# A change to a kernel

A Trainium2 kernel in Tile for eight cores. Each change is traced through the code before it is run; then its result is given, and at the end why.

## The inputs

From the reference program:

~~~python
D_MODEL = 1024
BATCH = 1
SEQ = 512
DEPTH = 1
GRID_W = 64
CTX_LEN = 256
EPS = 1e-6
MLA_HEADS = 8
MLA_NOPE = 64
MLA_ROPE = 32
MLA_V_HEAD = 64
MLA_Q_LORA = 384
MLA_KV_LORA = 256
MLA_WIDTH = MLA_HEADS * MLA_V_HEAD
MLA_SCALE = (MLA_NOPE + MLA_ROPE) ** -0.5
ROPE_AXIS_DIM = MLA_ROPE // 2
ROPE_THETA = 10000.0
Q_BLOCK = 128
GLA_HEADS = 4
GLA_HEAD_K = 128
GLA_HEAD_V = 128
GLA_KEY = GLA_HEADS * GLA_HEAD_K
GLA_VALUE = GLA_HEADS * GLA_HEAD_V
GLA_QSCALE = GLA_HEAD_K ** -0.5
GATE_RANK = 16
GATE_NORM = 16.0
GLA_CHUNK = 64
D_FF = 2816
CONV_W = 3
IN_SPLITS = (MLA_Q_LORA, MLA_KV_LORA, MLA_ROPE, GLA_KEY, GLA_KEY, GLA_VALUE, GLA_VALUE, 2 * GATE_RANK, 2 * D_MODEL)
IN_COLS = sum(IN_SPLITS)
kernel_name = "hybrid_mla_gla_convglu_dit"
~~~

## The kernel

This version passes the check below. Parts that the changes do not touch are left out, as marked.

~~~python
import numpy as np
import ml_dtypes
from concourse import mybir
import concourse.bass as bass
BF = mybir.dt.bfloat16
F32 = mybir.dt.float32
FR = mybir.dt.float32r
ACT = mybir.ActivationFunctionType
ALU = mybir.AluOpType
AX = mybir.AxisListType
# ... lines 11 to 19 stand in the diff
    return np.asarray(a, dtype=np.float32).astype(ml_dtypes.bfloat16)
def _consts():
    ident = np.eye(128, dtype=np.float32)
    blk = np.kron(np.eye(2), np.ones((64, 64)))
    per_dir = []
    s = np.arange(128)
    for d in range(2):
# ... lines 27 to 29 left out
        swap = ident
        tot = np.zeros((128, 2))
        tot[:64, 0] = 1
        tot[64:, 1] = 1
        par = np.zeros((128, 2))
        par[:, d] = 1
        per_dir.append(np.concatenate([L / 16, U / 16, L, swap, tot / 16, par], axis=1))
    cdir = _bf(np.stack(per_dir))
    t = np.arange(512)
    row, col = (t // 64).astype(np.float64), (t % 64).astype(np.float64)
    inv = 10000.0 ** (-np.arange(0, 16, 2) / 16.0)
    ar, ac = row[:, None] * inv, col[:, None] * inv
    ang = np.concatenate([ar, ar, ac, ac], axis=1)
    tq = np.concatenate([np.cos(ang).T, np.sin(ang).T], axis=0)
    tk = np.zeros((8, 64, 96))
    for r in range(8):
        tk[r, :, :64] = tq[:, 64 * r:64 * r + 64]
        tk[r, :32, 64:] = 1.0
    return _bf(ident), cdir, tq.astype(np.float32), tk.astype(np.float32)
def kernel(tc, ins, outs):
    nc = tc.nc
    out = outs[0]
    V, S, P, T, SY = nc.vector, nc.scalar, nc.gpsimd, nc.tensor, nc.sync
    ident_np, cdir_np, tq_np, tk_np = _consts()
    ident_d = nc.inline_tensor(ident_np, name="c_ident")
    cdir_d = nc.inline_tensor(cdir_np, name="c_dir")
    tq_d = nc.inline_tensor(tq_np, name="c_tq")
# ... lines 57 to 62 stand in the diff
    x, ctx = ins["x"][0], ins["ctx"][0]
    w_in, w_ada = ins["w_in"][0], ins["w_ada"][0]
    from contextlib import ExitStack
    with ExitStack() as es:
        sb = es.enter_context(tc.sbuf_pool(name="sb", bufs=1))
        wk = es.enter_context(tc.sbuf_pool(name="wk", bufs=2))
# ... lines 69 to 78 stand in the diff
            keep = name in PERSIST or pools["cur"] is None
            return (sb if keep else pools["cur"]).tile(list(shape), dt, name=name, tag=ALIAS.get(name, name))
        SYNC = mybir.DependencyInfo(mybir.DependencyClass.Sync, mybir.DependencyReason.DATA)
        def after(inst, name):
            tc.add_manual_dep(inst.ins, name, SYNC, reason="queue order")
        chain = []
        def ld(dst, src, depth=0, eng=None):
            i = (eng or SY).dma_start(out=dst, in_=src)
            if depth and len(chain) >= depth:
                after(i, chain[-depth].ins.name)
            chain.append(i)
            return i
        wada_v = w_ada.rearrange("(p k) c -> p k c", k=8)
# ... lines 92 to 98 stand in the diff
        ld(brow[:, 0:256], ins["b_ada"][:, bass.ds(pid * 256, 256)], eng=S)
        xo = T_([96, 1024], "xo")
# ... lines 101 to 107 stand in the diff
        vof = {}
# ... lines 109 to 130 stand in the diff
        ld(wgl[:], win_v[:, :, bass.ds(dr * 16 + 2720, 16)], DEP)
        ld(wkv[:, :, 0:128], win_v[:, :, bass.ds(gh * 128 + 1184, 128)], DEP)
        ld(wq[:], win_v[:, :, bass.ds(gh * 128 + 672, 128)], DEP)
        wdec = T_([17, 128], "wdec")
        ld(wdec[0:16, :], ins["gla_w_decay"][0][bass.ds(dr, 1), :, bass.ds(gh * 128, 128)].rearrange("a r c -> (a r) c"), DEP)
        ld(wdec[16:17, :], ins["gla_b_decay"][0][bass.ds(dr, 1), bass.ds(gh * 128, 128)], DEP)
        cdir = T_([128, 516], "cdir")
        ld(cdir[:], cdir_d[bass.ds(dr, 1), :, :].rearrange("a p c -> p (a c)"), DEP)
        Lc, Uc, Mk = (cdir[:, i * 128:(i + 1) * 128] for i in range(3))
        tot, par = cdir[:, 512:514], cdir[:, 514:516]
        ld(wkv[:, :, 128:256], win_v[:, :, bass.ds(gh * 128 + 1696, 128)], DEP)
        wuq = T_([128, 3, 128], "wuq")
        ld(wuq[:, :, 0:96], ins["w_uq"][0].rearrange("(k p) c -> p k c", p=128)[:, :, bass.ds(pid * 96, 96)], DEP)
        wuk = T_([128, 2, 128], "wuk")
        ld(wuk[:], ins["w_ukv"][0].rearrange("(k p) c -> p k c", p=128)[:, :, bass.ds(pid * 128, 128)], DEP)
        tq = T_([128, 512], "tq", F32)
        ld(tq[64:128, :], tq_d[:, :], DEP)
        wgt = T_([128, 3, 8, 128], "wgt")
        for g, c0 in enumerate((pid * 128 + 2752, pid * 128 + 3776, gh * 128 + 2208)):
            ld(wgt[:, g, :, :], win_v[:, :, bass.ds(c0, 128)], DEP)
        cw = T_([10, 352], "cw")
        ld(cw[0:9, :], ins["conv_w"][0].rearrange("a b c -> (a b) c")[:, bass.ds(pid * 352, 352)], DEP)
        ld(cw[9:10, :], ins["conv_b"][:, bass.ds(pid * 352, 352)], DEP)
        ld(brow[:, 256:768], ins["b_ada"][:, bass.ds(pid * 512 + 2048, 512)], DEP)
        wa2 = T_([128, 8, 512], "wa2")
        for q in range(2):
            ld(wa2[:, q * 4:q * 4 + 4, :], wada_v[:, q * 4:q * 4 + 4, bass.ds(pid * 512 + 2048, 512)], DEP)
        wbg = T_([128, 4, 1024], "wbg")
        wbm = T_([128, 4, 1024], "wbm")
        wo = T_([128, 8, 1024], "wo")
        for t, nm, nk in ((wbg, "w_br_gla", 4), (wbm, "w_br_mla", 4), (wo, "w_out", 8)):
            v = ins[nm][0].rearrange("(k p) c -> p k c", p=128)
            for q in range(0, nk, 2):
                ld(t[:, q:q + 2, :], v[:, q:q + 2, :], DEP)
        wup_v = ins["w_up"][0].rearrange("(k p) c -> p k c", p=128)
        wug = T_([128, 8, 352], "wug")
        wuv = T_([128, 8, 352], "wuv")
        for t, c0 in ((wug, 2816), (wuv, 0)):
            for q in range(2):
                ld(t[:, q * 4:q * 4 + 4, :], wup_v[:, q * 4:q * 4 + 4, bass.ds(pid * 352 + c0, 352)], DEP)
        wd = T_([128, 3, 1024], "wd")
# ... lines 172 to 177 stand in the diff
        epst = sb.tile([128, 1], F32, name="epst")
        V.memset(epst[:], EPS)
        def rsqrt(dst, src, n=128):
            S.activation(dst, src, ACT.Ln, bias=epst[0:n, :])
            S.activation(dst, dst, ACT.Exp, scale=-0.5)
        e = T_([128, 16], "silu_e", F32)
        cv = cvec[:].rearrange("p c k -> p (c k)")
        V.tensor_scalar(e[:], cv, -80.0, None, ALU.max)
        S.activation(e[:], e[:], ACT.Exp, scale=-1.0)
        V.tensor_scalar(e[:], e[:], 1.0, None, ALU.add)
        V.reciprocal(e[:], e[:])
        sc = T_([128, 2, 8], "sc")
        V.tensor_tensor(sc[:].rearrange("p c k -> p (c k)"), cv, e[:], ALU.mult)
        def mod_part(name, w, nblk, boff):
            pm = mm(f"pm_{name}", (128, nblk, 2))
# ... lines 193 to 197 left out
        def bcast(dst, src, pattern, kind):
            with tc.collective(replica_groups=G8, shared_outs=[dst], sems=1) as cc:
                (rs,) = cc.sems
                inc = cc.remote_dma_broadcast_einops(dst, src, remote_sem=rs, **{kind: pattern})
                cc.wait_inc(rs, inc, acquire=[dst])
# ... lines 203 to 220 left out
        vec = T_([128, 30], "vec", F32)
        V.tensor_copy(vec[:], pv[:])
        def vcol(nm):
            o, n = vof[nm]
            return vec[:, o:o + n]
# ... lines 226 to 234 left out
        xT = T_([128, 512], "xT")
        S.copy(xT[:], pxo[:])
        m1v = mod1[:].rearrange("p r (b c) -> p (r b) c", c=2)
        g1 = T_([128, 2, 8], "g1", F32)
        sh1 = T_([128, 2, 8], "sh1", F32)
# ... lines 240 to 252 left out
        def xstat(j0):
            for j in (j0, j0 + 1):
                junk = wk.tile([128, 1024], BF, name="junk", tag="junk", bufs=2)
                if j % 2:
                    V.scalar_tensor_tensor(junk[:], xt[j], 1.0 / 1024.0, xt[j], ALU.mult, ALU.mult, accum_out=ssq[:, j:j + 1])
                else:
                    S.activation(junk[:], xt[j], ACT.Square, scale=1.0 / 32.0, accum_out=ssq[:, j:j + 1])
            rsqrt(rs[:, j0:j0 + 2], ssq[:, j0:j0 + 2])
            for j in (j0, j0 + 1):
                V.tensor_scalar(xt[j], xt[j], rs[:, j:j + 1], None, ALU.mult)
        xstat(4)
        plr = mm("plr", (128, 480))
        for b in (3, 4, 5, 0, 1, 2):
            n = 64 if b < 3 else 96
            of = b * 64 if b < 3 else 192 + (b - 3) * 96
# ... lines 268 to 273 stand in the diff
        pss = mm("pss", (128, 160))
        for b in range(2):
# ... lines 276 to 281 stand in the diff
        kvs = T_([128, 3, 96], "kvs")
        P.memset(kvs[:, 2, :], 0.0)
        t1 = T_([128, 96], "t1", F32)
        t2 = T_([128, 96], "t2", F32)
# ... lines 286 to 291 stand in the diff
            V.scalar_tensor_tensor(qs[:, b, :], plr[:, b * 64:b * 64 + 64], vcol("q_norm_g")[:, b:b + 1], rlr[:, 0:64], ALU.mult, ALU.mult)
        kvg = T_([128, 3, 8, 96], "kvg")
# ... lines 294 to 371 stand in the diff
            P.tensor_scalar(wt[:, :, a, 0, :], wr[:, :, a, 1, :], -1.0, None, ALU.mult)
            P.tensor_copy(wt[:, :, a, 1, :], wr[:, :, a, 0, :])
        wvp = T_([128, 2, 128], "wvp")
        parf = T_([128, 2], "parf", F32)
        P.tensor_copy(parf[:], par)
        for k in range(2):
            for a in range(2):
                P.tensor_scalar(wvp[:, k, a * 64:(a + 1) * 64], wuk[:, k, 64:128], parf[:, a:a + 1], None, ALU.mult)
# ... lines 380 to 385 stand in the diff
        for k in range(3):
            T.matmul(pqq[:], wuq[:, k, :], qf[:, k, :], start=(k == 0), stop=(k == 2))
        S.copy(qa[0:64, :], pqq[0:64, :])
        u1 = T_([128, 512], "u1", F32)
        u2 = T_([128, 512], "u2", F32)
# ... lines 391 to 438 stand in the diff
            for i in range(3):
                for k in range(2):
                    T.matmul(pvv[:, i, :], kvf[:, k, (j0 + i) * 128:(j0 + i + 1) * 128], wvp[:, k, :], start=(k == 0), stop=(k == 1))
            S.copy(vp[:, j0:j0 + 3, :], pvv[:])
        puc = mm("puc", (128, 4, 128))
        pul = wide("pul", (128, 8, 128))
        for i in range(2):
            T.matmul(puc[:, 2 * i:2 * i + 2, :], kd[:, 4 + i, :], v2[:, i, :, :], start=True, stop=True)
        for c in range(2):
            h = slice(c * 64, c * 64 + 64)
            for j in range(4):
                T.matmul(pul[:, c * 4 + j, :], kd[h, j, :], vk[h, j, 128:256], start=True, stop=True)
        sth = T_([128, 8, 128], "sth", FR)
# ... lines 452 to 457 left out
        V.tensor_copy(st[:, 0, :], puc[:, bass.ds(dyn(0, 4), 1), :].rearrange("p a f -> p (a f)"))
        prev = st[:, 0, :]
        for i in range(1, 4):
            nxt = st[:, i % 2, :] if i < 3 else sth[:, bass.ds(dyn(0, 8), 1), :].rearrange("p a f -> p (a f)")
            V.scalar_tensor_tensor(nxt, prev, dec[:, bass.ds(dyn(i, 4) + 8, 1)], puc[:, bass.ds(dyn(i, 4), 1), :].rearrange("p a f -> p (a f)"), ALU.mult, ALU.add)
            prev = nxt
        for i in range(7):
# ... lines 465 to 532 stand in the diff
        ms2 = T_([128, 4], "ms2", F32)
        V.tensor_copy(ms2[:], pm2[:, :, 0])
        mod2 = T_([128, 8, 4], "mod2", F32)
# ... lines 536 to 648 stand in the diff
~~~

## The check

Each version is built for the chip and then run in the instruction-level simulator with its race detector on. The run must end, and the outputs must be finite and agree with the reference within bounds. A version can fail by a data race, a semaphore race, a deadlock, NaN or inf, wrong values, a read of memory that it has not written, or a refusal by the build. The simulator fills memory that was never written with NaN and refuses most reads of bytes that still belong to an earlier tile. Tile gives a tile its slot at its first write; tiles of one tag take their slots in the order in which the code first writes them, while other ready work may be reordered; a deadlock over slots is found when the kernel is built. The race detector takes semaphore waits and drains, with what follows from them, as order. Queue order serves between TensorE's matmuls and transposes, except in the row-tile case below; on another engine it does not order a compute instruction's write after an earlier compute instruction's read, whatever the distance. It also counts as data races, when nothing orders them, two engines on one PSUM bank and 32-partition quadrant, reads included; two matmuls from different row tiles of one tiling mode into one bank and quadrant; and two Pool instructions in which different Q7 cores both read or both write the same 16 partitions, the cores being counted from each operand's start partition. A wait on an engine's compute instruction covers its earlier compute instructions. Most reads of SBUF or PSUM bytes last written under another tensor's name are refused, padding included.

## Change 1, to the kernel above

~~~diff
--- before.py
+++ after.py
@@ -11,9 +11,9 @@
 G8 = [list(range(8))]
 EPS = 1e-6
 PERSIST = set(
-    "ident vrow xo wbm wbg wo cw cwT ones sc brow wa2 vec gr_ mlr gtr wug wuv wd xT".split()
+    "ident vrow xo wbm wbg wo cw cwT ones sc brow wa2 vec gr_ mlr gtr wug wuv wd xT gfb".split()
 )
-ALIAS = {"u1": "eb", "u2": "en"}
+ALIAS = {"pt_": "wlr", "gm": "xall"}
 def input_shard_spec():
     return {}
 def _bf(a):
@@ -57,6 +57,7 @@
     tk_d = nc.inline_tensor(tk_np, name="c_tk")
     ET = mybir.EngineType
     regs = [ET.SP, ET.Activation, ET.DVE]
+    cvec_src = (ins["c"][0], ins["c_ctx"])
     pid = nc.partition_id(engines=regs)
     dr = nc.snap(pid % 2, engines=regs)
     gh = nc.snap(pid // 2, engines=[ET.SP, ET.Activation])
@@ -69,10 +70,9 @@
         ps = es.enter_context(tc.psum_pool(name="ps", bufs=1))
         def mm(name, shape=(128, 512), dt=F32):
             return ps.tile(list(shape), dt, name=name, tag="mm", bufs=4)
-        def acc(name, shape=(128, 512), dt=F32):
-            return ps.tile(list(shape), dt, name=name, tag="acc", bufs=2)
         def wide(name, shape=(128, 1024), dt=F32):
-            return ps.tile(list(shape), dt, name=name, tag="wide", bufs=1)
+            return ps.tile(list(shape), dt, name=name, tag="wide", bufs=2)
+        es.enter_context(tc.manual_schedule(engines={ET.PE, ET.DVE, ET.Activation, ET.SP}))
         early = tc.sbuf_pool(name="early", bufs=1)
         pools = {"cur": early.__enter__()}
         def T_(shape, name, dt=BF):
@@ -92,7 +92,7 @@
         win_v = w_in.rearrange("(k p) c -> p k c", p=128)
         cvec = T_([128, 2, 8], "cvec")
         ld(cvec[:, 0, :], ins["c"][0].rearrange("(p k) -> p k", k=8))
-        ld(cvec[:, 1, :], ins["c_ctx"].rearrange("(p k) -> p k", k=8))
+        ld(cvec[:, 1, :], ins["c_ctx"].rearrange("(p k) -> p k", k=8), eng=S)
         wa1 = T_([128, 8, 256], "wa1")
         brow = T_([1, 768], "brow")
         ld(wa1[:], wada_v[:, :, bass.ds(pid * 256, 256)], eng=S)
@@ -101,7 +101,7 @@
         ld(xo[0:64, :], x[bass.ds(pid * 64, 64), :])
         ld(xo[64:96, :], ctx[bass.ds(pid * 32, 32), :])
         ident = T_([128, 128], "ident")
-        ld(ident[:], ident_d[:, :], eng=S)
+        P.dma_start(out=ident[:], in_=ident_d[:, :])
         vrow = T_([30, 128], "vrow")
         vec_src = [("norm1_g", 8), ("q_norm_g", 3), ("kv_norm_g", 2), ("norm2_g", 8), ("final_g", 8), ("gla_norm_g", 1)]
         o = 0
@@ -109,22 +109,22 @@
         for nm, n in vec_src:
             a = ins[nm]
             a = a if len(a.shape) == 1 else a[0]
-            ld(vrow[o:o + n, :], a.rearrange("(k p) -> k p", p=128))
+            P.dma_start(out=vrow[o:o + n, :], in_=a.rearrange("(k p) -> k p", p=128))
             vof[nm] = (o, n)
             o += n
         wlr = T_([128, 8, 768], "wlr")
         xall = T_([128, 6, 1024], "xall")
         xt = [xall[:, j, :] for j in range(6)]
-        DEP = 2
+        DEP = 3
         del chain[:]
         ld(wlr[:, :, 384:640], win_v[:, :, 384:640])
         ld(wlr[:, :, 704:736], win_v[:, :, 640:672])
-        ld(wlr[:, :, 0:384], win_v[:, :, 0:384], DEP)
-        tk = T_([128, 96], "tk", F32)
-        ld(tk[64:128, :], tk_d[bass.ds(pid, 1), :, :].rearrange("a p c -> (a p) c"), DEP)
+        ld(wlr[:, :, 0:384], win_v[:, :, 0:384])
         ld(xall[:, 4:6, :], ctx.rearrange("(j p) f -> p j f", p=128), DEP)
         ld(xall[:, 0:2, :], x[0:256, :].rearrange("(j p) f -> p j f", p=128), DEP)
         ld(xall[:, 2:4, :], x[256:512, :].rearrange("(j p) f -> p j f", p=128), DEP)
+        tk = T_([128, 96], "tk", F32)
+        ld(tk[64:128, :], tk_d[bass.ds(pid, 1), :, :].rearrange("a p c -> (a p) c"), DEP)
         wkv = T_([128, 8, 256], "wkv")
         wgl = T_([128, 8, 16], "wgl")
         wq = T_([128, 8, 128], "wq")
@@ -172,6 +172,9 @@
         wdn = ins["w_down"][0]
         ld(wd[:, 0:2, :], wdn[bass.ds(pid * 352, 256), :].rearrange("(k p) c -> p k c", p=128), DEP)
         ld(wd[0:96, 2, :], wdn[bass.ds(pid * 352 + 256, 96), :], DEP)
+        gfb = T_([128, 512], "gfb")
+        for i in range(2):
+            ld(gfb[i * 64:(i + 1) * 64, :], ins["final_g"][i * 512:(i + 1) * 512].partition_broadcast(64), DEP)
         S.preload_act_table_set("natural_log_exp_and_others")
         ones = T_([128, 128], "ones")
         V.memset(ones[:], 1.0)
@@ -268,6 +271,21 @@
             for k in range(8):
                 T.matmul(plr[:, of:of + n], wlr[:, k, b * 128:(b + 1) * 128], hown[:, k, 0:n], start=(k == 0), stop=False)
                 T.matmul(plr[:, of:of + n], wlr[:, k, b * 128:(b + 1) * 128], hlo[:, k, 0:n], start=False, stop=(k == 7))
+        xstat(0)
+        xstat(2)
+        hl = T_([128, 8, 512], "hl")
+        hc = T_([128, 8, 256], "hc")
+        pls = {}
+        def h_trans(k):
+            pl = mm(f"pl{k}", (128, 768), BF)
+            for j in range(6):
+                T.transpose(pl[:, j * 128:(j + 1) * 128], xt[j][:, k * 128:(k + 1) * 128], ident[:])
+            pls[k] = pl
+        def h_mod(k):
+            V.tensor_scalar(hl[:, k, :], pls[k][:, 0:512], g1[:, 0, k:k + 1], sh1[:, 0, k:k + 1], ALU.mult, ALU.add)
+            S.activation(hc[:, k, :], pls[k][:, 512:768], ACT.Identity, scale=g1[:, 1, k:k + 1], bias=sh1[:, 1, k:k + 1])
+        h_trans(0)
+        h_trans(1)
         sq = T_([128, 384], "sq")
         S.activation(sq[:, 192:384], plr[:, 192:384], ACT.Square, scale=1.0 / 16.0)
         S.activation(sq[:, 0:192], plr[:, 0:192], ACT.Square, scale=384 ** -0.5)
@@ -276,6 +294,7 @@
             T.matmul(pss[:, 64:160], ones[:], sq[:, 192 + b * 96:288 + b * 96], start=(b == 0), stop=(b == 1))
         for b in range(3):
             T.matmul(pss[:, 0:64], ones[:], sq[:, b * 64:(b + 1) * 64], start=(b == 0), stop=(b == 2))
+        h_mod(0)
         rlr = T_([128, 160], "rlr", F32)
         rsqrt(rlr[:], pss[:])
         qs = T_([128, 3, 64], "qs")
@@ -286,6 +305,7 @@
         V.tensor_tensor(t1[64:96, :], plr[64:96, 384:480], tk[64:96, :], ALU.mult)
         V.tensor_tensor(t2[64:96, :], plr[96:128, 384:480], tk[96:128, :], ALU.mult)
         V.tensor_tensor(kvs[64:96, 2, :], t1[64:96, :], t2[64:96, :], ALU.add)
+        h_mod(1)
         for b in range(2):
             V.scalar_tensor_tensor(kvs[:, b, :], plr[:, 192 + b * 96:288 + b * 96], vcol("kv_norm_g")[:, b:b + 1], rlr[:, 64:160], ALU.mult, ALU.mult)
         for b in range(3):
@@ -294,78 +314,34 @@
         bcast(kvg[:], kvs[:], "R p b f -> S p b R f", "repeat")
         qg = T_([128, 3, 8, 64], "qg")
         bcast(qg[:], qs[:], "R p b f -> S p b R f", "repeat")
-        xstat(0)
-        xstat(2)
-        hl = T_([128, 8, 512], "hl")
-        hc = T_([128, 8, 256], "hc")
-        pq = acc("pq")
-        pkT = acc("pkT")
+        pqk = wide("pqk")
+        pq, pkT = pqk[:, 0:512], pqk[:, 512:1024]
         pgl = wide("pgl", (16, 1024))
-        pls = {}
-        def h_trans(k):
-            pl = mm(f"pl{k}", (128, 512), BF)
-            pc = mm(f"pc{k}", (128, 256), BF)
-            for j in range(4):
-                T.transpose(pl[:, j * 128:(j + 1) * 128], xt[j][:, k * 128:(k + 1) * 128], ident[:])
-            for j in range(2):
-                T.transpose(pc[:, j * 128:(j + 1) * 128], xt[4 + j][:, k * 128:(k + 1) * 128], ident[:])
-            pls[k] = (pl, pc)
-        def h_mod(k):
-            pl, pc = pls[k]
-            for c, (dst, src) in enumerate(((hl[:, k, :], pl[:]), (hc[:, k, :], pc[:]))):
-                if (k + c) % 2 == 0:
-                    V.tensor_scalar(dst, src, g1[:, c, k:k + 1], sh1[:, c, k:k + 1], ALU.mult, ALU.add)
-                else:
-                    S.activation(dst, src, ACT.Identity, scale=g1[:, c, k:k + 1], bias=sh1[:, c, k:k + 1])
-        h_trans(0)
         for k in range(8):
-            h_mod(k)
-            if k < 7:
-                h_trans(k + 1)
             f = dict(start=(k == 0), stop=(k == 7))
             T.matmul(pgl[:, 0:512], wgl[:, k, :], hl[:, k, :], **f)
             T.matmul(pgl[:, 512:768], wgl[:, k, :], hc[:, k, :], **f)
-            T.matmul(pq[:], wq[:, k, :], hl[:, k, :], **f)
-            T.matmul(pkT[:], wkv[:, k, 0:128], hl[:, k, :], **f)
+            T.matmul(pq, wq[:, k, :], hl[:, k, :], **f)
+            T.matmul(pkT, wkv[:, k, 0:128], hl[:, k, :], **f)
+            if k < 6:
+                h_trans(k + 2)
+                h_mod(k + 2)
         glT = T_([32, 768], "glT")
         P.memset(glT[:], 1.0)
-        S.copy(glT[0:16, 512:768], pgl[:, 512:768])
-        V.tensor_copy(glT[0:16, 0:512], pgl[:, 0:512])
         lsg = T_([128, 6, 128], "lsg")
         ab = T_([128, 6, 128], "ab", F32)
         vk = T_([128, 6, 256], "vk")
+        dk = T_([128, 6, 128], "dk", F32)
+        dec = T_([128, 12], "dec", F32)
+        kd = T_([128, 6, 128], "kd")
         def htile(j, k):
             return hl[:, k, j * 128:(j + 1) * 128] if j < 4 else hc[:, k, (j - 4) * 128:(j - 3) * 128]
-        def decay_pair(j0):
-            pg = mm(f"pg{j0}", (128, 2, 128))
-            for i in range(2):
-                T.matmul(pg[:, i, :], glT[0:17, (j0 + i) * 128:(j0 + i + 1) * 128], wdec[:], start=True, stop=True)
-            a = ab[:, j0:j0 + 2, :]
-            S.activation(a, pg[:], ACT.Abs)
-            S.activation(a, a, ACT.Exp, scale=-1.0)
-            S.activation(a, a, ACT.Ln, bias=1.0)
-            V.scalar_tensor_tensor(lsg[:, j0:j0 + 2, :], pg[:], 0.0, a, ALU.min, ALU.subtract)
-        def kv_pair(j0):
+        def kv_pair(j0, copy):
             pk = mm(f"pk{j0}", (128, 2, 256))
             for i in range(2):
                 for k in range(8):
                     T.matmul(pk[:, i, :], htile(j0 + i, k), wkv[:, k, :], start=(k == 0), stop=(k == 7))
-            V.tensor_copy(vk[:, j0:j0 + 2, :], pk[:])
-        for j0 in (4, 0, 2):
-            decay_pair(j0)
-        pb = mm("pb")
-        for j in range(4):
-            T.matmul(pb[:, j * 128:(j + 1) * 128], lsg[:, j, :], Lc, start=True, stop=True)
-        lnq = T_([128, 1], "lnq", F32)
-        P.memset(lnq[:], float(np.log(128.0 ** -0.5)))
-        eb = T_([128, 512], "eb", F32)
-        en = T_([128, 512], "en", F32)
-        S.activation(eb[:], pb[:], ACT.Exp, bias=lnq[:])
-        S.activation(en[:], pb[:], ACT.Exp, scale=-1.0)
-        qe = T_([128, 512], "qe", FR)
-        ke = T_([128, 512], "ke", FR)
-        V.tensor_tensor(qe[:], pq[:], eb[:], ALU.mult)
-        V.tensor_tensor(ke[:], pkT[:], en[:], ALU.mult)
+            copy(vk[:, j0:j0 + 2, :], pk[:])
         wr = wuq[:, :, 64:96].rearrange("p k (a h e) -> p k a h e", a=2, h=2)
         wt = wuq[:, :, 96:128].rearrange("p k (a h e) -> p k a h e", a=2, h=2)
         for a in range(2):
@@ -380,6 +356,45 @@
         ka = T_([97, 768], "ka", FR)
         qa = T_([97, 512], "qa", FR)
         P.memset(ka[96:97, :].bitcast(F32), 1.0)
+        nm = T_([128, 4, 128], "nm")
+        P.memset(nm[:], 0.0)
+        v2 = T_([128, 2, 2, 128], "v2")
+        P.memset(v2[:], 0.0)
+        V.tensor_copy(glT[0:16, 0:512], pgl[:, 0:512])
+        S.copy(glT[0:16, 512:768], pgl[:, 512:768])
+        kv_pair(4, V.tensor_copy)
+        for c in range(2):
+            P.tensor_copy(v2[c * 64:c * 64 + 64, :, c, :], vk[c * 64:c * 64 + 64, 4:6, 128:256])
+        for j0 in (4, 0, 2):
+            pg = mm(f"pg{j0}", (128, 2, 128))
+            for i in range(2):
+                T.matmul(pg[:, i, :], glT[0:17, (j0 + i) * 128:(j0 + i + 1) * 128], wdec[:], start=True, stop=True)
+            a = ab[:, j0:j0 + 2, :]
+            S.activation(a, pg[:], ACT.Abs)
+            S.activation(a, a, ACT.Exp, scale=-1.0)
+            S.activation(a, a, ACT.Ln, bias=1.0)
+            V.scalar_tensor_tensor(lsg[:, j0:j0 + 2, :], pg[:], 0.0, a, ALU.min, ALU.subtract)
+        for j0, n in ((4, 2), (0, 4)):
+            pu = mm(f"pu{j0}", (128, n, 128))
+            for i in range(n):
+                T.matmul(pu[:, i, :], Uc, lsg[:, j0 + i, :], start=True, stop=True)
+            S.activation(dk[:, j0:j0 + n, :], pu[:], ACT.Exp)
+        pdc = mm("pdc", (128, 12))
+        for j in range(6):
+            T.matmul(pdc[:, 2 * j:2 * j + 2], lsg[:, j, :], tot, start=True, stop=True)
+        pb = mm("pb")
+        for j in range(4):
+            T.matmul(pb[:, j * 128:(j + 1) * 128], lsg[:, j, :], Lc, start=True, stop=True)
+        lnq = T_([128, 1], "lnq", F32)
+        P.memset(lnq[:], float(np.log(128.0 ** -0.5)))
+        eb = T_([128, 512], "eb", F32)
+        en = T_([128, 512], "en", F32)
+        S.activation(eb[:], pb[:], ACT.Exp, bias=lnq[:])
+        S.activation(en[:], pb[:], ACT.Exp, scale=-1.0)
+        S.activation(dec[:], pdc[:], ACT.Exp)
+        kv_pair(0, V.tensor_copy)
+        P.tensor_tensor(kd[:, 4:6, :], vk[:, 4:6, 0:128], dk[:, 4:6, :], ALU.mult)
+        P.tensor_tensor(kd[:, 0:2, :], vk[:, 0:2, 0:128], dk[:, 0:2, :], ALU.mult)
         kvf = kvg[:].rearrange("p b r f -> p b (r f)")
         qf = qg[:].rearrange("p b r f -> p b (r f)")
         pqq = mm("pqq")
@@ -391,48 +406,50 @@
         V.tensor_tensor(u1[64:96, :], pqq[64:96, :], tq[64:96, :], ALU.mult)
         V.tensor_tensor(u2[64:96, :], pqq[96:128, :], tq[96:128, :], ALU.mult)
         V.tensor_tensor(qa[64:96, :], u1[64:96, :], u2[64:96, :], ALU.add)
+        P.tensor_copy(ka[64:96, :], kvf[64:96, 2, :])
         for n0, n in ((0, 512), (512, 256)):
             pkn = mm(f"pkn{n0}", (64, n))
             for k in range(2):
                 T.matmul(pkn[:], wuk[:, k, 0:64], kvf[:, k, n0:n0 + n], start=(k == 0), stop=(k == 1))
             S.copy(ka[0:64, n0:n0 + n], pkn[:])
-        V.tensor_copy(ka[64:96, :], kvf[64:96, 2, :])
-        kv_pair(4)
-        nm = T_([128, 4, 128], "nm")
-        P.memset(nm[:], 0.0)
+        qe = T_([128, 512], "qe", FR)
+        ke = T_([128, 512], "ke", FR)
+        V.tensor_tensor(qe[:], pq, eb[:], ALU.mult)
+        V.tensor_tensor(ke[:], pkT, en[:], ALU.mult)
+        kv_pair(2, S.copy)
+        P.tensor_tensor(kd[:, 2:4, :], vk[:, 2:4, 0:128], dk[:, 2:4, :], ALU.mult)
         nmf = T_([128, 4], "nmf", F32)
-        pmr = acc("pmr")
         def row_max(j):
             pw = wide(f"pw{j}", (128, 768))
             for n0, n in ((0, 512), (512, 256)):
                 T.matmul(pw[:, n0:n0 + n], qa[0:96, j * 128:(j + 1) * 128], ka[0:96, n0:n0 + n], start=True, stop=True)
             V.reduce_max(nmf[:, j:j + 1], pw[:], axis=AX.X)
-            V.tensor_scalar(nm[:, j, 96:97], nmf[:, j:j + 1], -1.0, None, ALU.mult)
-            T.matmul(pmr[:, j * 128:(j + 1) * 128], nm[:, j, :], ident[:], start=True, stop=True)
-        v2 = T_([128, 2, 2, 128], "v2")
-        P.memset(v2[:], 0.0)
-        for c in range(2):
-            P.tensor_copy(v2[c * 64:c * 64 + 64, :, c, :], vk[c * 64:c * 64 + 64, 4:6, 128:256])
         row_max(0)
-        kv_pair(0)
-        dk = T_([128, 6, 128], "dk", F32)
-        dec = T_([128, 12], "dec", F32)
-        kd = T_([128, 6, 128], "kd")
-        for j0, n in ((4, 2), (0, 4)):
-            pu = mm(f"pu{j0}", (128, n, 128))
-            for i in range(n):
-                T.matmul(pu[:, i, :], Uc, lsg[:, j0 + i, :], start=True, stop=True)
-            S.activation(dk[:, j0:j0 + n, :], pu[:], ACT.Exp)
-        pdc = mm("pdc", (128, 12))
-        for j in range(6):
-            T.matmul(pdc[:, 2 * j:2 * j + 2], lsg[:, j, :], tot, start=True, stop=True)
-        S.activation(dec[:], pdc[:], ACT.Exp)
+        at = T_([128, 4, 128], "at")
+        pa = mm("pa")
+        for j in range(4):
+            sl = slice(j * 128, (j + 1) * 128)
+            T.matmul(pa[:, sl], ke[:, sl], qe[:, sl], start=True, stop=True)
+        V.tensor_tensor(at[:], pa[:].rearrange("p (j f) -> p j f", j=4), Mk.unsqueeze(1).to_broadcast([128, 4, 128]), ALU.mult)
         row_max(1)
-        kv_pair(2)
-        V.tensor_tensor(kd[:], vk[:, :, 0:128], dk[:], ALU.mult)
-        row_max(2)
-        row_max(3)
-        V.tensor_copy(qa[96:97, :], pmr[96:97, :])
+        gts = T_([128, 8, 3, 64], "gts")
+        gm = T_([128, 3, 512], "gm", F32)
+        def gate(g):
+            pgt_ = mm(f"pgt_{g}")
+            for k in range(8):
+                T.matmul(pgt_[:], wgt[:, g, k, :], hl[:, k, :], start=(k == 0), stop=(k == 7))
+            m = gm[:, g, :]
+            V.tensor_scalar(m, pgt_[:], -80.0, None, ALU.max)
+            S.activation(m, m, ACT.Exp, scale=-1.0)
+            S.activation(m, m, ACT.Ln, bias=1.0)
+            dst = gts[:, :, g, :]
+            mv = m.rearrange("p (s f) -> p s f", f=64)
+            if g < 2:
+                S.activation(dst, mv, ACT.Exp, scale=-1.0)
+                return None
+            S.activation(m, m, ACT.Exp, scale=-1.0)
+            return lambda: V.scalar_tensor_tensor(dst, pgt_[:].rearrange("p (s f) -> p s f", f=64), vcol("gla_norm_g"), mv, ALU.mult, ALU.mult)
+        gr_fin = gate(2)
         vp = T_([128, 6, 128], "vp")
         for j0 in (0, 3):
             pvv = mm(f"pvv{j0}", (128, 3, 128))
@@ -465,68 +482,66 @@
             nxt = sth[:, bass.ds(dyn(i + 1, 8), 1), :].rearrange("p a f -> p (a f)")
             V.scalar_tensor_tensor(nxt, prev, dec[:, bass.ds(dyn(i, 8), 1)], pul[:, bass.ds(dynb(i), 1), :].rearrange("p a f -> p (a f)"), ALU.mult, ALU.add)
             prev = nxt
-        pt_ = T_([128, 6, 512], "pt_")
-        poo = acc("poo")
-        psm = acc("psm")
-        for j in range(6):
-            pst = mm(f"pst{j}")
-            T.matmul(pst[:], ka[:, j * 128:(j + 1) * 128], qa[:], start=True, stop=True)
-            S.activation(pt_[:, j, :], pst[:], ACT.Exp, scale=float(96 ** -0.5))
-            T.matmul(poo[:], vp[:, j, :], pt_[:, j, :], start=(j == 0), stop=(j == 5))
-            T.matmul(psm[:], ones[:], pt_[:, j, :], start=(j == 0), stop=(j == 5))
-        rc = T_([128, 512], "rc", F32)
-        S.activation(rc[:], psm[:], ACT.Ln)
-        S.activation(rc[:], rc[:], ACT.Exp, scale=-1.0)
-        mls = T_([128, 8, 64], "mls")
-        V.tensor_tensor(mls[:].rearrange("p s f -> p (s f)"), poo[:], rc[:], ALU.mult)
-        mlr = T_([128, 8, 64], "mlr")
-        bcast(mlr[:], mls[:], "R p S f -> S p R f", "rearrange")
-        at = T_([128, 4, 128], "at")
+        gate(0)
+        row_max(2)
         gs = T_([128, 8, 64], "gs")
-        po = wide("po", (128, 512))
+        po = mm("po")
         for j in range(4):
-            pa = mm(f"pa{j}", (128, 128))
             sl = slice(j * 128, (j + 1) * 128)
-            T.matmul(pa[:], ke[:, sl], qe[:, sl], start=True, stop=True)
-            V.tensor_tensor(at[:, j, :], pa[:], Mk, ALU.mult)
             T.matmul(po[:, sl], vk[:, j, 128:256], at[:, j, :], start=True, stop=False)
             for c in range(2):
                 s2 = slice(j * 128 + c * 64, j * 128 + c * 64 + 64)
                 T.matmul(po[:, s2], sth[:, 2 * j + c, :], qe[:, s2], start=False, stop=(c == 1))
-        V.tensor_copy(gs[:].rearrange("p s f -> p (s f)"), po[:])
+        S.copy(gs[:].rearrange("p s f -> p (s f)"), po[:])
         gr_ = T_([128, 8, 64], "gr_")
         bcast(gr_[:], gs[:], "R p S f -> S p R f", "rearrange")
-        gts = T_([128, 8, 3, 64], "gts")
-        gm = T_([128, 2, 512], "gm", F32)
-        for g in (2, 0, 1):
-            pgt_ = mm(f"pgt_{g}")
-            for k in range(8):
-                T.matmul(pgt_[:], wgt[:, g, k, :], hl[:, k, :], start=(k == 0), stop=(k == 7))
-            m = gm[:, g % 2, :]
-            V.tensor_scalar(m, pgt_[:], -80.0, None, ALU.max)
-            S.activation(m, m, ACT.Exp, scale=-1.0)
-            S.activation(m, m, ACT.Ln, bias=1.0)
-            dst = gts[:, :, g, :]
-            if g < 2:
-                S.activation(dst, m.rearrange("p (s f) -> p s f", f=64), ACT.Exp, scale=-1.0)
-            else:
-                S.activation(m, m, ACT.Exp, scale=-1.0)
-                V.scalar_tensor_tensor(dst, pgt_[:].rearrange("p (s f) -> p s f", f=64), vcol("gla_norm_g"), m.rearrange("p (s f) -> p s f", f=64), ALU.mult, ALU.mult)
+        row_max(3)
+        V.tensor_scalar(nm[:, :, 96], nmf[:], -1.0, None, ALU.mult)
+        pmr = mm("pmr")
+        for j in range(4):
+            T.matmul(pmr[:, j * 128:(j + 1) * 128], nm[:, j, :], ident[:], start=True, stop=True)
+        V.tensor_copy(qa[96:97, :], pmr[96:97, :])
+        gr_fin()
+        pt_ = T_([128, 6, 512], "pt_")
+        pos = wide("pos")
+        poo, psm = pos[:, 0:512], pos[:, 512:1024]
+        def s_t(j):
+            pst = mm(f"pst{j}")
+            T.matmul(pst[:], ka[:, j * 128:(j + 1) * 128], qa[:], start=True, stop=True)
+            S.activation(pt_[:, j, :], pst[:], ACT.Exp, scale=float(96 ** -0.5))
+        def pv_(j):
+            T.matmul(psm, ones[:], pt_[:, j, :], start=(j == 0), stop=(j == 5))
+            T.matmul(poo, vp[:, j, :], pt_[:, j, :], start=(j == 0), stop=(j == 5))
+        s_t(0)
+        s_t(1)
+        gate(1)
         gtr = T_([128, 8, 3, 64], "gtr")
         bcast(gtr[:].rearrange("p r g f -> p r (g f)"), gts[:].rearrange("p s g f -> p s (g f)"), "R p S f -> S p R f", "rearrange")
+        for j in range(2, 6):
+            s_t(j)
+            pv_(j - 2)
+        pv_(4)
+        pv_(5)
+        rc = T_([128, 512], "rc", F32)
+        S.activation(rc[:], psm, ACT.Ln)
+        S.activation(rc[:], rc[:], ACT.Exp, scale=-1.0)
+        mls = T_([128, 8, 64], "mls")
+        V.tensor_tensor(mls[:].rearrange("p s f -> p (s f)"), poo, rc[:], ALU.mult)
+        mlr = T_([128, 8, 64], "mlr")
+        bcast(mlr[:], mls[:], "R p S f -> S p R f", "rearrange")
         early.__exit__(None, None, None)
         late = es.enter_context(tc.sbuf_pool(name="late", bufs=1, reuse_waits="tile"))
         pools["cur"] = late
         cwT = T_([128, 3, 10], "cwT", F32)
-        dg = T_([128, 3, 9, 128], "dg")
+        dg = T_([128, 2, 9, 128], "dg")
         msz = [128, 128, 96]
+        pcw = mm("pcw", (128, 3, 10), BF)
         for m in range(3):
-            n = msz[m]
-            pcw = mm(f"pcw{m}", (128, 10), BF)
-            T.transpose(pcw[0:n, :], cw[:, m * 128:m * 128 + n], ident[0:10, 0:10])
-            V.tensor_copy(cwT[0:n, m, :], pcw[0:n, :])
-            for t in range(9):
-                P.tensor_scalar(dg[0:n, m, t, :], ident[0:n, :], cwT[0:n, m, t:t + 1], None, ALU.mult)
+            T.transpose(pcw[0:msz[m], m, :], cw[:, m * 128:m * 128 + msz[m]], ident[0:10, 0:10])
+        for m in range(3):
+            S.copy(cwT[0:msz[m], m, :], pcw[0:msz[m], m, :])
+        for m in range(2):
+            P.tensor_tensor(dg[:, m, :, :], ident[:].unsqueeze(1).to_broadcast([128, 9, 128]), cwT[:, m, 0:9].unsqueeze(2).to_broadcast([128, 9, 128]), ALU.mult)
         gp = T_([128, 3, 10, 66], "gp")
         P.memset(gp[:], 0.0)
         pm2 = mod_part("b", wa2, 4, 256)
@@ -536,113 +551,185 @@
         bcast(mod2[:], ms2[:], "R p f -> S p R f", "repeat")
         m2 = mod2[:].rearrange("p r b -> p (r b)")
         gt1, sh2, sc2, gt2 = (m2[:, i * 8:(i + 1) * 8] for i in range(4))
-        g2 = T_([128, 8], "g2", F32)
-        V.scalar_tensor_tensor(g2[:], sc2, 1.0, vcol("norm2_g"), ALU.add, ALU.mult)
-        def bc(ap):
-            return ap.unsqueeze(2).to_broadcast([128, 8, 64])
+        def bc(ap, n=8):
+            return ap.unsqueeze(2).to_broadcast([128, n, 64])
         def v3(t):
             return t[:].rearrange("p (b f) -> p b f", f=64)
         og = T_([128, 256], "og", F32)
+        og3 = og[:].rearrange("p (h f) -> p h f", h=4)
         grv = gr_[:].rearrange("p (h d) f -> p h d f", d=2)
-        V.tensor_tensor(og[:].rearrange("p (h f) -> p h f", h=4), grv[:, :, 0, :], grv[:, :, 1, :], ALU.add)
+        V.tensor_tensor(og3, grv[:, :, 0, :], grv[:, :, 1, :], ALU.add)
         sqo = T_([128, 256], "sqo")
         S.activation(sqo[:], og[:], ACT.Square, scale=128 ** -0.5)
         pso = mm("pso", (128, 256))
         T.matmul(pso[:], ones[:], sqo[:], start=True, stop=True)
         ro_ = T_([128, 256], "ro_", F32)
         rsqrt(ro_[:], pso[:])
-        V.tensor_tensor(og[:].rearrange("p (h f) -> p h f", h=4), og[:].rearrange("p (h f) -> p h f", h=4), gtr[:, 0:8:2, 2, :], ALU.mult)
+        V.tensor_tensor(og3, og3, gtr[:, 0:8:2, 2, :], ALU.mult)
         yg = T_([128, 256], "yg")
         V.tensor_tensor(yg[:], og[:], ro_[:], ALU.mult)
         pbg = mm("pbg")
         for b in range(8):
             for k in range(4):
                 T.matmul(pbg[:, b * 64:(b + 1) * 64], wbg[:, k, b * 128:(b + 1) * 128], yg[:, k * 64:(k + 1) * 64], start=(k == 0), stop=(k == 3))
+        mg2 = T_([128, 512], "mg2")
+        V.tensor_tensor(v3(mg2), v3(pbg), gtr[:, :, 1, :], ALU.mult)
         om = T_([128, 256], "om")
         mrv = mlr[:].rearrange("p (h d) f -> p h d f", d=2)
         V.tensor_tensor(om[:].rearrange("p (h f) -> p h f", h=4), mrv[:, :, 0, :], mrv[:, :, 1, :], ALU.add)
-        pbm = mm("pbm")
+        pmx = wide("pmx")
+        px = [pmx[:, (b // 4) * 512 + (b % 4) * 64:(b // 4) * 512 + (b % 4) * 64 + 64] for b in range(8)]
+        pbm = wide("pbm")
+        def gla_mix(b):
+            for k in range(8):
+                T.matmul(px[b], wo[:, k, b * 128:(b + 1) * 128], mg2[:, k * 64:(k + 1) * 64], start=(k == 0 and b % 4 == 0), stop=False)
+        for b in range(4):
+            gla_mix(b)
+        mgb = T_([128, 512], "mgb")
+        for h in range(2):
+            for b in range(4 * h, 4 * h + 4):
+                for k in range(4):
+                    T.matmul(pbm[:, h * 512 + (b % 4) * 64:h * 512 + (b % 4) * 64 + 64], wbm[:, k, b * 128:(b + 1) * 128], om[:, k * 64:(k + 1) * 64], start=(k == 0), stop=(k == 3))
+            V.tensor_tensor(v3(mgb)[:, 4 * h:4 * h + 4, :], pbm[:, h * 512:h * 512 + 256].rearrange("p (b f) -> p b f", f=64), gtr[:, 4 * h:4 * h + 4, 0, :], ALU.mult)
+        for b in range(4, 8):
+            gla_mix(b)
+        x1 = T_([128, 512], "x1", F32)
+        x1g = T_([128, 512], "x1g", F32)
+        g2 = T_([128, 8], "g2", F32)
+        V.scalar_tensor_tensor(g2[:], sc2, 1.0, vcol("norm2_g"), ALU.add, ALU.mult)
+        s2_ = T_([128, 512], "s2_")
+        p_n2 = mm("p_n2", (128, 64))
+        for h in range(2):
+            for b in range(4 * h, 4 * h + 4):
+                for k in range(8):
+                    T.matmul(px[b], wo[:, k, b * 128:(b + 1) * 128], mgb[:, k * 64:(k + 1) * 64], start=False, stop=(k == 7 and b % 4 == 3))
+            for b in range(4 * h, 4 * h + 4):
+                cs = slice(b * 64, b * 64 + 64)
+                V.scalar_tensor_tensor(x1[:, cs], px[b], gt1[:, b:b + 1], xT[:, cs], ALU.mult, ALU.add)
+            hs = slice(h * 256, h * 256 + 256)
+            S.activation(s2_[:, hs], x1[:, hs], ACT.Square, scale=1.0 / 32.0)
         for b in range(8):
-            for k in range(4):
-                T.matmul(pbm[:, b * 64:(b + 1) * 64], wbm[:, k, b * 128:(b + 1) * 128], om[:, k * 64:(k + 1) * 64], start=(k == 0), stop=(k == 3))
-        mg = T_([128, 512], "mg", F32)
-        mg2 = T_([128, 512], "mg2", F32)
-        mgb = T_([128, 512], "mgb")
-        V.tensor_tensor(v3(mg2), v3(pbg), gtr[:, :, 1, :], ALU.mult)
-        V.tensor_tensor(v3(mg), v3(pbm), gtr[:, :, 0, :], ALU.mult)
-        V.tensor_tensor(mgb[:], mg[:], mg2[:], ALU.add)
-        pmx = mm("pmx")
-        for b in range(8):
+            T.matmul(p_n2[:], ones[:], s2_[:, b * 64:(b + 1) * 64], start=(b == 0), stop=(b == 7))
+        V.tensor_tensor(v3(x1g), v3(x1), bc(g2[:]), ALU.mult)
+        r2 = T_([128, 64], "r2", F32)
+        rsqrt(r2[:], p_n2[:])
+        h2 = T_([128, 512], "h2")
+        h2g = []
+        for h in range(2):
+            V.tensor_tensor(v3(h2)[:, 4 * h:4 * h + 4, :], v3(x1g)[:, 4 * h:4 * h + 4, :], r2[:].unsqueeze(1).to_broadcast([128, 4, 64]), ALU.mult)
+            t = T_([128, 8, 4, 64], f"h2g{h}")
+            bcast(t[:].rearrange("p r b f -> p r (b f)"), h2[:, h * 256:h * 256 + 256], "R p f -> S p R f", "repeat")
+            h2g.append(t)
+        sh2b = T_([128, 8], "sh2b")
+        V.tensor_copy(sh2b[:], sh2)
+        pub = mm("pub", (128, 6))
+        for i in range(6):
+            w, m = (wug, wuv)[i // 3], i % 3
+            n = msz[m]
             for k in range(8):
-                T.matmul(pmx[:, b * 64:(b + 1) * 64], wo[:, k, b * 128:(b + 1) * 128], mgb[:, k * 64:(k + 1) * 64], start=(k == 0), stop=(k == 7))
-        x1 = T_([128, 512], "x1", F32)
-        V.tensor_tensor(v3(x1), v3(pmx), bc(gt1), ALU.mult)
-        V.tensor_tensor(x1[:], x1[:], xT[:], ALU.add)
-        def rms(xin, name):
-            s_ = T_([128, 512], f"s_{name}")
-            S.activation(s_[:], xin[:], ACT.Square, scale=1.0 / 32.0)
-            p_ = mm(f"p_{name}", (128, 64))
-            for b in range(8):
-                T.matmul(p_[:], ones[:], s_[:, b * 64:(b + 1) * 64], start=(b == 0), stop=(b == 7))
-            r_ = T_([128, 64], f"r_{name}", F32)
-            rsqrt(r_[:], p_[:])
-            return r_[:].unsqueeze(1).to_broadcast([128, 8, 64])
-        r2 = rms(x1, "n2")
-        h2f = T_([128, 512], "h2f", F32)
-        h2 = T_([128, 512], "h2")
-        V.tensor_tensor(v3(h2f), v3(x1), r2, ALU.mult)
-        V.tensor_tensor(v3(h2f), v3(h2f), bc(g2[:]), ALU.mult)
-        V.tensor_tensor(v3(h2), v3(h2f), bc(sh2), ALU.add)
-        h2g = T_([128, 8, 8, 64], "h2g")
-        bcast(h2g[:].rearrange("p r b f -> p r (b f)"), h2[:], "R p f -> S p R f", "repeat")
+                T.matmul(pub[0:n, i:i + 1], w[:, k, m * 128:m * 128 + n], sh2b[:, k:k + 1], start=(k == 0), stop=(k == 7))
+        ub = T_([128, 6], "ub", F32)
+        V.memset(ub[:], 0.0)
+        for i in range(6):
+            n = msz[i % 3]
+            V.tensor_copy(ub[0:n, i:i + 1], pub[0:n, i:i + 1])
+        x1h = T_([128, 512], "x1h")
+        x1l = T_([128, 512], "x1l")
+        def perm(t):
+            return t[:].rearrange("p (b s f) -> p s b f", s=2, f=64)
+        x1p = x1[:].rearrange("p (s b f) -> p s b f", s=2, f=64)
+        S.copy(perm(x1h), x1p)
+        V.tensor_tensor(perm(x1l), x1p, perm(x1h), ALU.subtract)
+        pfw = wide("pfw")
+        for b in range(4):
+            f = pfw[:, (b // 2) * 512 + (b % 2) * 128:(b // 2) * 512 + (b % 2) * 128 + 128]
+            T.matmul(f, x1h[:, b * 128:(b + 1) * 128], ident[:], start=(b % 2 == 0), stop=False)
+            T.matmul(f, x1l[:, b * 128:(b + 1) * 128], ident[:], start=False, stop=False)
         gl = T_([128, 3, 512], "gl")
         ac = T_([128, 3, 512], "ac")
-        for m in range(3):
-            n = msz[m]
-            pgt = mm(f"pgt{m}")
-            for k in range(8):
-                T.matmul(pgt[0:n, :], wug[:, k, m * 128:m * 128 + n], h2g[:, :, k, :], start=(k == 0), stop=(k == 7))
-            S.copy(gp[0:n, m, 1:9, 1:65], pgt[0:n, :].rearrange("p (r f) -> p r f", f=64))
-        for m in range(3):
+        cv2 = T_([96, 512], "cv2", F32)
+        pgt = [mm(f"pgt{m}") for m in range(3)]
+        for h in range(2):
+            for m in range(3):
+                n = msz[m]
+                for k in range(4 * h, 4 * h + 4):
+                    T.matmul(pgt[m][0:n, :], wug[:, k, m * 128:m * 128 + n], h2g[h][:, :, k % 4, :], start=(k == 0), stop=(k == 7))
+        for m in (0, 1):
+            S.activation(gp[:, m, 1:9, 1:65], pgt[m][:].rearrange("p (r f) -> p r f", f=64), ACT.Identity, bias=ub[:, m:m + 1])
+        V.tensor_scalar(gp[0:96, 2, 1:9, 1:65], pgt[2][0:96, :].rearrange("p (r f) -> p r f", f=64), ub[0:96, 2:3], None, ALU.add)
+        cvv = cv2[:].rearrange("p (r f) -> p r f", f=64)
+        for t in range(9):
+            dy, dx = t // 3, t % 3
+            src = gp[0:96, 2, dy:dy + 8, dx:dx + 64]
+            if t == 0:
+                V.tensor_scalar(cvv, src, cwT[0:96, 2, 0:1], None, ALU.mult)
+            else:
+                V.scalar_tensor_tensor(cvv, src, cwT[0:96, 2, t:t + 1], cvv, ALU.mult, ALU.add)
+        def val(m):
             n = msz[m]
             pvl = mm(f"pvl{m}")
             for k in range(8):
-                T.matmul(pvl[0:n, :], wuv[:, k, m * 128:m * 128 + n], h2g[:, :, k, :], start=(k == 0), stop=(k == 7))
-            pcv = acc(f"pcv{m}")
+                T.matmul(pvl[0:n, :], wuv[:, k, m * 128:m * 128 + n], h2g[k // 4][:, :, k % 4, :], start=(k == 0), stop=(k == 7))
+            return pvl
+        pvl = [val(0)]
+        pcv = wide("pcv")
+        for m in range(2):
             for t in range(9):
                 dy, dx = t // 3, t % 3
-                T.matmul(pcv[0:n, :], dg[0:n, m, t, 0:n], gp[0:n, m, dy:dy + 8, dx:dx + 64], start=(t == 0), stop=(t == 8))
-            S.activation(gl[0:n, m, :], pcv[0:n, :], ACT.Gelu, bias=cwT[0:n, m, 9:10])
-            V.tensor_tensor(ac[0:n, m, :], pvl[0:n, :], gl[0:n, m, :], ALU.mult)
-        pf = acc("pf")
+                T.matmul(pcv[:, m * 512:(m + 1) * 512], dg[:, m, t, :], gp[:, m, dy:dy + 8, dx:dx + 64], start=(t == 0), stop=(t == 8))
+            S.activation(gl[:, m, :], pcv[:, m * 512:(m + 1) * 512], ACT.Gelu, bias=cwT[:, m, 9:10])
+        pvl += [val(1), val(2)]
+        S.activation(gl[0:96, 2, :], cv2[:], ACT.Gelu, bias=cwT[0:96, 2, 9:10])
+        S.preload_act_table_set("natural_log_exp_and_others")
+        for m in range(3):
+            n = msz[m]
+            V.scalar_tensor_tensor(ac[0:n, m, :], pvl[m][0:n, :], ub[0:n, 3 + m:4 + m], gl[0:n, m, :], ALU.add, ALU.mult)
+        pairm = T_([128, 128], "pairm", F32)
+        for i in range(2):
+            P.tensor_copy(pairm[:, i * 64:(i + 1) * 64], ident[:, 0:64])
+            P.tensor_tensor(pairm[:, i * 64:(i + 1) * 64], pairm[:, i * 64:(i + 1) * 64], ident[:, 64:128], ALU.add)
+        drs = []
         for h in range(2):
             dn = T_([128, 8, 4, 64], f"dn{h}")
-            drr = T_([128, 8, 256], f"drr{h}")
-            for bb in range(4):
-                b = 4 * h + bb
-                pdn = mm(f"pdn{b}")
-                for m in range(3):
-                    n = msz[m]
-                    T.matmul(pdn[:], wd[0:n, m, b * 128:(b + 1) * 128], ac[0:n, m, :], start=(m == 0), stop=(m == 2))
-                eng = S.copy if b % 2 else V.tensor_copy
-                eng(dn[:, :, bb, :], pdn[:].rearrange("p (s f) -> p s f", f=64))
-            bcast(drr[:], dn[:].rearrange("p s b f -> p s (b f)"), "R p S f -> S p R f", "rearrange")
-            for r in range(8):
-                T.matmul(pf[:, h * 256:(h + 1) * 256], ident[:], drr[:, r, :], start=(r == 0), stop=(r == 7))
-        x2 = T_([128, 512], "x2", F32)
-        V.tensor_tensor(v3(x2), v3(pf), bc(gt2), ALU.mult)
-        V.tensor_tensor(x2[:], x2[:], x1[:], ALU.add)
-        r3 = rms(x2, "n3")
-        y = T_([128, 512], "y")
-        V.tensor_tensor(v3(x2), v3(x2), r3, ALU.mult)
-        V.tensor_tensor(v3(y), v3(x2), bc(vcol("final_g")), ALU.mult)
-        pfo = mm("pfo", (64, 1024), BF)
-        for b in range(8):
-            T.transpose(pfo[:, b * 128:(b + 1) * 128], y[:, b * 64:(b + 1) * 64], ident[:])
-        os_ = T_([64, 1024], "os_")
-        V.tensor_copy(os_[:, 0:512], pfo[:, 0:512])
-        S.copy(os_[:, 512:1024], pfo[:, 512:1024])
-        oall = T_([64, 8, 1024], "oall")
-        bcast(oall[:], os_[:], "R p f -> S p R f", "repeat")
-        for q in range(4):
-            (SY if q % 2 else S).dma_start(out=out[0, q * 128:(q + 1) * 128, :].rearrange("(r p) f -> p r f", p=64), in_=oall[:, 2 * q:2 * q + 2, :])
+            drr = T_([128, 8, 4, 64], f"drr{h}")
+            blocks = (2 * h, 2 * h + 4, 2 * h + 1, 2 * h + 5)
+            pd = []
+            for b in blocks:
+                p = mm(f"pdn{b}")
+                for m in range(2):
+                    T.matmul(p[:], wd[:, m, b * 128:(b + 1) * 128], ac[:, m, :], start=(m == 0), stop=False)
+                pd.append(p)
+            for i, b in enumerate(blocks):
+                T.matmul(pd[i][:], wd[0:96, 2, b * 128:(b + 1) * 128], ac[0:96, 2, :], start=False, stop=True)
+                src = pd[i][:].rearrange("p (s f) -> p s f", f=64)
+                if i % 2:
+                    S.activation(dn[:, :, i, :], src, ACT.Copy, scale=gt2[:, b:b + 1])
+                else:
+                    V.tensor_scalar(dn[:, :, i, :], src, gt2[:, b:b + 1], None, ALU.mult)
+            bcast(drr[:].rearrange("p r b f -> p r (b f)"), dn[:].rearrange("p s b f -> p s (b f)"), "R p S f -> S p R f", "rearrange")
+            drs.append(drr)
+        x2g = T_([128, 512], "x2g", F32)
+        s3 = T_([128, 512], "s3")
+        ss = T_([128, 2], "ss", F32)
+        for h in range(2):
+            for b in range(2):
+                f = pfw[:, h * 512 + b * 128:h * 512 + b * 128 + 128]
+                for r in range(8):
+                    T.matmul(f, drs[h][:, r, 2 * b:2 * b + 2, :].rearrange("p b f -> p (b f)"), ident[:], start=False, stop=(r == 7 and b == 1))
+            hs = slice(h * 256, h * 256 + 256)
+            S.activation(s3[:, hs], pfw[:, h * 512:h * 512 + 256], ACT.Square, scale=1.0 / 32.0, accum_out=ss[:, h:h + 1])
+            V.tensor_tensor(x2g[:, hs], pfw[:, h * 512:h * 512 + 256], gfb[:, hs], ALU.mult)
+        pss3 = mm("pss3", (128, 1))
+        for h in range(2):
+            T.matmul(pss3[:], pairm[:], ss[:, h:h + 1], start=(h == 0), stop=(h == 1))
+        r3 = T_([128, 1], "r3", F32)
+        rsqrt(r3[:], pss3[:])
+        os_ = T_([128, 512], "os_")
+        V.tensor_scalar(os_[:, 0:256], x2g[:, 0:256], r3[:], None, ALU.mult)
+        S.activation(os_[:, 256:512], x2g[:, 256:512], ACT.Copy, scale=r3[:])
+        ov = out[0].rearrange("(r t) c -> t r c", t=64)
+        for h in range(2):
+            oall = T_([128, 8, 256], f"oall{h}")
+            bcast(oall[:], os_[:, h * 256:(h + 1) * 256], "R p f -> S p R f", "repeat")
+            for i in range(2):
+                (SY if i else S).dma_start(out=ov[:, :, i * 512 + h * 256:i * 512 + h * 256 + 256], in_=oall[i * 64:(i + 1) * 64, :, :])
~~~

### Trace

1. Hunks in order.
- PERSIST gains `gfb`; ALIAS becomes `pt_`→`wlr`, `gm`→`xall`; `u1`/`u2` get own tags. `cvec_src` is unused.
- PSUM: `acc` (2 banks) goes, `wide` gets bufs=2 (4 banks), `mm` keeps 4; `manual_schedule` on PE, DVE, ACT, SP.
- Loads: `ident`, `vrow` on Pool; DEP 3; `gfb` by two DMAs.
- `xstat`, `h_trans`, `h_mod` move up; `pl{k}` is one (128,768) BF tile; `pqk` replaces `pq`, `pkT`.
- Middle reordered: `kv_pair`, `pg`, `pu`, `pdc`, `pb`, `row_max`, `gate`, `s_t`/`pv_`; `kd` and `ka[64:96]` on Pool.
- Late: `pcw` shared, `dg` for m<2, `px` accumulation, split `h2g`, `pub`/`ub`, third conv block on DVE, `pfw`, `gt2` folded into `dn`, new output layout.

2. PSUM space: 4×1 + 2×2 = 8 banks. `pl` is 768×2 = 1536 bytes, one bank; `pqk`, `pgl`, `pos`, `pmx`, `pbm`, `pfw`, `pcv` take two. The total fits exactly.

3. Does in-order issue deadlock on `mm` slots? `plr` is live, then `pl0`, `pl1`, `pss` make four; `h_mod(0)` and `h_mod(1)` need no fifth tile, and the `kvs` and `qs` lines end `plr` and `pss` before `h_trans(2)`. In the loop, k=0 reads `hl[:,0,:]`, then makes `pl2`; k=5 makes `pl7`; k=7 reads index 7, all written earlier. Middle: `pgt_2` stays until `gr_fin()`; beside it come `puc`, `pgt_0`, `po`, `pmr`, each read before more than four are live. Late: three `pgt`, evacuated before `pvl0`; three `pvl`, read by `ac` before `pdn`; four `pdn`, all first written before their reads, exactly four slots. The second h waits for evacuations that precede it in program order. No cycle.

4. `wide`: `pqk`+`pgl`; `pgl` ends at the `glT` copies, `pqk` at `ke`. `pw0` can use `pgl`'s slot; `pw1`, `pul`, `pw2`, `pw3`, `pos` follow with earlier readers already in program order. `pmx`+`pbm`, then `pfw` (first written after the last reads of both), then `pcv` beside `pfw`. No third live tile.

5. Bank conflicts: `h_mod` lets DVE read `pls[k][:, 0:512]` and ACT read `[:, 512:768]` of the same bank. The Trainium skill's PSUM page makes two readers a collision. They belong to one tile, and Tile serialises two engines on one bank within a tensor, so this costs time only. `pgl`'s two copies, `px` halves, `pbm` halves and `pcv` halves are in separate banks.

6. Aliases: `pt_` needs 6×512×2 = 6144 bytes against 12288 of `wlr`; `gm` 3×512×4 = 6144 against 12288 of `xall`. The last printed reader of `wlr` is the `plr` loop and of `xall` is `h_trans(7)`; `gate(2)` and `s_t(0)` come later. Early SBUF falls by 10240 and rises by 4096, plus 1024 for `gfb`; space is not a concern.

7. Pool: `P.tensor_copy(ka[64:96, :], kvf[64:96, 2, :])` starts at partition 64, so cores 0 and 1 serve partitions 64–95. Does it meet another core on the same bytes? Pool's other write to `ka` is row 96, outside 64–95; `kvg` has no other printed Pool compute reader. `v2` with c=1 reads `vk` columns 128:256 from start 64, while `kd` reads columns 0:128 from start 0: different bytes, but the same partitions read by different cores, which is a pair under the check's rule unless something orders the two. The memset of `v2` and its copies overlap in bytes, with different cores; that is a tracked dependency on which Tile places a wait. No PSUM operand reaches Pool: `dg` reads `ident` and `cwT`, `pairm` reads `ident`.

8. Softmax operands: `nm[:, :, 96]` gets the four negated maxima after its memset; `pmr` row 96 goes to `qa[96:97]` before `s_t(0)`. `pv_(0)` starts both accumulations in separate banks; j=5 stops them. `gts` group 2 is written by `gr_fin()`, 0 and 1 by `gate`, all before `gtr`'s broadcast. The closure keeps its own `dst`, `mv`, `pgt_`.

9. Is `px` accumulation destroyed by a start flag? Bank 0: b=0,k=0 starts and clears the bits; b=1..3 find clear bits and overwrite. `mgb` products add with start False. Bank 1 begins at b=4 likewise. By the PSUM page this is the legal idiom of one first matmul per bank with disjoint columns. `pfw`: b=0 and b=2 start banks 0 and 1; b=1, b=3 overwrite on clear bits; `x1l` and later the eight `drs` terms add. `pfw` has no intermediate start.

10. `pcw`: transposes of ten 2-byte columns at byte offsets 0, 20, 40, each even in length and word aligned, so pairs land rightly. `cwT` rows 0:96 for m=2 are the only ones read there. `dg` for m<2 uses all 128 rows, all written.

11. Shift folding: `h2` is now x1·g2·r2 without `sh2`; `pub` column i is wᵀ·sh2, with i=0..2 from `wug`, 3..5 from `wuv`. `ub` is added to `gp`'s interior only, so conv padding stays zero, as before; `ac` adds `ub[:, 3+m]`. Each `pub` start clears bits of finished columns, not data. `cv2` is written by tap 0, then eight taps add with `cwT[.., t]`.

12. Output layout: `x1h[:, b*128:...]` holds blocks b and b+4, so `pfw` partitions are (s, token) and columns are features of block s·4+b. For h=1: blocks 2, 6, 3, 7; `drs[1][:, r, 0:2]` gives 2 and 6, matching `pfw` column 512, which got b=2. `gt2[:, b:b+1]` scales the same block. `gfb` rows i·64 hold `final_g[i*512:...]`, and column h·256 matches feature s·512+h·256. `ov[:, :, i*512 + h*256: +256]` takes `oall` partitions i·64. All agree.

13. Norm: `ss` sums 256 columns per half with scale 1/32 squared; `pairm[k,m]` is 1 where k≡m mod 64, so `pss3` adds both halves' partitions and both h: 1024 features. Both operands are F32. The hi/lo split of `x1` keeps error near 2^-16; scaling by `gt2` before bf16 rounding changes only rounding.

14. Operands: `ACT.Copy` with a `[128,1]` scale is legal as the engine's scale may be a pointer operand; the Trainium skill mentions special operand handling for Copy without forbidding it. `final_g` must be 1-D for the slice `[i * 512:(i + 1) * 512]` ahead of `partition_broadcast(64)`; its shape is not printed, though `len(a.shape) == 1` shows some entry is. `gfb` is written before the `x2g` read.

15. Load chain: after `del chain[:]` three unconditional loads precede `chain[-3]`. Collectives grow by two (`h2g` and `oall` in halves), each with `sems=1` and the same order on every core. Moving the `mlr` block to just before `early.__exit__` puts no early tile after its end.

16. Weighing: no certain fault is found. The riskiest new access is the start-False accumulation into `pfw` and `px`, closed by `start=(b % 2 == 0)` and `start=(k == 0 and b % 4 == 0)`. Remaining doubt lies in Pool core pairs around `ka[64:96]` and `v2`, and in builder rules on new operands. The forecast is a pass.

Verdict before the run: it passes the check (chance of passing: 73 in 100).

### Result

The version passed the check.

## Why change 1 passed

A near version deadlocked:

~~~text
concourse.bass_interp.DeadlockException: Deadlock detected!
Tile u1_692 (needed by I-694, InstTensorTensor from kernel.py::406) is waiting for a slot of tag 'eb' of pool 'early' (bufs=1); all of that tag's slots are held by eb_662.
If the tiles on a line above must be live at the same time, raise bufs= for their tag or give some of them another tag.
Core 0, ins I-695, InstTensorTensor from kernel.py::407 deadlocked waiting for instruction I-694, InstTensorTensor from kernel.py::406 to start in instruction I-695
Core 0, ins I-696, InstTensorTensor from kernel.py::408 deadlocked waiting for instruction I-694, InstTensorTensor from kernel.py::406 to complete in instruction I-696
[cut]
~~~

From that version to this one (the hunks that bear on the fault; 4 others are left out):

~~~diff
--- before.py
+++ after.py
@@ -14,5 +14,5 @@
     "ident vrow xo wbm wbg wo cw cwT ones sc brow wa2 vec gr_ mlr gtr wug wuv wd xT gfb".split()
 )
-ALIAS = {"u1": "eb", "u2": "en"}
+ALIAS = {"pt_": "wlr", "gm": "xall"}
 def input_shard_spec():
     return {}
~~~

The order that decides is in the middle of the kernel. `eb` and `en` are now written by `S.activation(eb[:], pb[:], ACT.Exp, bias=lnq[:])` and its neighbour, but their readers, `V.tensor_tensor(qe[:], pq, eb[:], ALU.mult)` and the `ke` line, moved below the `u1`, `u2` and `qa[64:96, :]` operations. In the kernel before the change, `qe` and `ke` stood above `u1` and no `manual_schedule` held DVE to code order, so `eb` and `en` were free in time for `ALIAS = {"u1": "eb", "u2": "en"}`.

The near version kept that alias. Its message says `u1_692`, needed by I-694, waits for a slot of tag `eb`, with bufs=1, held by `eb_662`. `eb` can be released only after `qe` reads it, and `qe` is a DVE instruction below I-694 in a queue that `manual_schedule` keeps in code order. I-694 therefore waits for a read that can only issue after it.

`ALIAS = {"pt_": "wlr", "gm": "xall"}` gives `u1` and `u2` tags of their own. The two new aliases share with tiles whose last printed reads, the `plr` loop and `h_trans(7)`, come earlier. The deciding rule, one slot per buffer of a tag until its readers finish, comes from the message and the check. The deadlocked build gave no program; a chip run of the passing version was not run.

The trace in hindsight. The forecast was right. One detail of step 3 is false, without effect on the verdict: `pss` is last read by `rsqrt(rlr[:], pss[:])`, not by the `kvs` and `qs` lines, which read `rlr`; its slot is still free before `h_trans(2)`. Steps 3 and 4 carried most of the verdict, walking slots in `mm` and `wide`; step 6 checked only the new aliases. The danger that the near run shows was never named: step 1 notes that `u1`/`u2` get own tags, and step 6 counts their 4096 bytes, but no step observes that `qe` and `ke` now follow `u1` and `u2`, which makes those tags necessary.

Step 14 left open whether `final_g` is 1-D, and step 3 did not list `pvv0` and `pvv3` beside `pgt_2`, though the printed `S.copy` into `vp` reads each of them at once. The pass settles the step 16 doubts about the Pool pairs and the operands, for the builder and the checker only.

To carry over. When a change moves the reads of a tile below the first write of another tile that shares its single-buffer tag, on an engine held to code order, check that every reader of the first still precedes that write. An alias that was safe in the old order must be checked again in the new one.
